# A change to a kernel

A Trainium2 kernel in Tile for eight cores. Each change is traced through the code before it is run; then its result is given, and at the end why.

## The inputs

From the reference program:

~~~python
D_MODEL = 1024
BATCH = 1
SEQ = 2048
DEPTH = 1
EPS = 1e-6
GLA_HEADS = 4
GLA_DK = 48
GLA_DV = 96
GLA_QK_WIDTH = GLA_HEADS * GLA_DK
GLA_WIDTH = GLA_HEADS * GLA_DV
GLA_RANK = 16
GLA_GATE_NORM = 16.0
GLA_CHUNK = 64
FOX_HEADS = 6
FOX_DH = 64
FOX_WIDTH = FOX_HEADS * FOX_DH
FOX_BLOCK = 128
MEM_LEN = 256
MEM_HEADS = 4
MEM_DH = 64
MEM_WIDTH = MEM_HEADS * MEM_DH
MIX_WIDTH = GLA_WIDTH + FOX_WIDTH + MEM_WIDTH
IN_SPLITS = (GLA_QK_WIDTH, GLA_QK_WIDTH, GLA_WIDTH, GLA_RANK, GLA_WIDTH,
             FOX_WIDTH, FOX_WIDTH, FOX_WIDTH, FOX_HEADS, FOX_WIDTH,
             MEM_WIDTH, MEM_WIDTH)
IN_COLS = sum(IN_SPLITS)
kernel_name = "hymba_gla_fox_memory_block"
_drawn_inputs = setup_float32
def setup_float32(seed: int = 0) -> dict:
    key = jax.random.key(0)
    ks = jax.random.split(key, 14)
    f32 = jnp.float32
    nrm = lambda k, s: jax.random.normal(k, s, f32)
    return {
        "x": nrm(ks[0], (BATCH, SEQ, D_MODEL)),
        "mem": nrm(ks[1], (BATCH, MEM_LEN, D_MODEL)),
        "norm_g": 1.0 + 0.02 * nrm(ks[2], (DEPTH, D_MODEL)),
        "w_in": nrm(ks[3], (DEPTH, D_MODEL, IN_COLS)) * D_MODEL ** -0.5,
        "w_alpha_up": nrm(ks[4], (DEPTH, GLA_RANK, GLA_QK_WIDTH)) * GLA_RANK ** -0.5,
        "b_alpha": 0.1 * nrm(ks[5], (DEPTH, GLA_QK_WIDTH)),
        "b_forget": 2.0 + 0.5 * nrm(ks[6], (DEPTH, FOX_HEADS)),
        "gla_norm_g": 1.0 + 0.02 * nrm(ks[7], (DEPTH, GLA_DV)),
        "mem_norm_g": 1.0 + 0.02 * nrm(ks[8], (DEPTH, D_MODEL)),
        "w_mem_kv": nrm(ks[9], (DEPTH, D_MODEL, 2 * MEM_WIDTH)) * D_MODEL ** -0.5,
        "w_out": nrm(ks[10], (DEPTH, MIX_WIDTH, D_MODEL)) * MIX_WIDTH ** -0.5,
        "final_norm_g": 1.0 + 0.02 * nrm(ks[11], (D_MODEL,)),
    }
def setup_float32(seed=0):
    import zlib
    import numpy as np
    out = dict(_drawn_inputs(seed))
    spreads = {}
    factors = {'norm_g': 3.728,
     'b_alpha': 3.483,
     'gla_norm_g': 8.0,
     'mem_norm_g': 8.0,
     'final_norm_g': 2.829}
    for name, (base, spread) in spreads.items():
        noise = np.random.default_rng([zlib.crc32(name.encode()), seed]).standard_normal(out[name].shape)
        drawn = base * np.exp(spread * noise) if base else spread * noise
        out[name] = __import__('jax').numpy.asarray(drawn.astype(out[name].dtype))
    for name, factor in factors.items():
        out[name] = (out[name] * factor).astype(out[name].dtype)
    return out
def setup_inputs():
    return {k: jnp.asarray(v).astype(jnp.bfloat16) for k, v in setup_float32(0).items()}
~~~

## The kernel

This version passes the check below. Parts that the changes do not touch are left out, as marked.

~~~python
import ml_dtypes
# ... lines 2 to 7 stand in the diff
ALU = mybir.AluOpType
X = mybir.AxisListType.X
NEG = -1.0e30
EPS = 1e-6
# ... lines 12 to 18 stand in the diff
    for r in range(8):
# ... lines 20 to 25 stand in the diff
    kb = np.zeros((8, 2), np.int64)
    for R in range(8):
        kb[R, 0] = R
        kb[R, 1] = 15 - R
    pre = np.zeros((96, 96), np.float32)
    for a in range(96):
        for b in range(96):
            if a % 6 == b % 6 and kb[a // 12, (a // 6) % 2] < kb[b // 12, (b // 6) % 2]:
                pre[a, b] = 1.0
    tri = np.triu(np.ones((128, 128), np.float32))
    i = np.arange(128)
    tri_nat = np.where(i[None, :] <= i[:, None], 0.0, NEG)
    tri_t = np.where(i[:, None] <= i[None, :], 0.0, NEG)
    gm = ((i[:, None] <= i[None, :]) & (i[:, None] // 64 == i[None, :] // 64)).astype(np.float32)
    hot = np.zeros((128, 3, 128), np.float32)
    for a in range(3):
        hot[a, a] = 1.0
    cb = np.concatenate([np.eye(128), tri_nat, tri_t, gm, hot.reshape(128, 384)], 1)
    cf = np.zeros((128, 128 + 96), np.float32)
    cf[:, :128] = tri
    cf[:96, 128:] = pre
    bf = ml_dtypes.bfloat16
    return ptab, krow.reshape(8, 3, 12288).astype(bf), drow.astype(bf), cb.astype(bf), cf
def kernel(tc, ins, outs):
    nc = tc.nc
    groups = [list(range(8))]
    ptab_d, krow_d, drow_d, cb_d, cf_d = (
        nc.inline_tensor(t, name=n) for t, n in zip(_tables(), ("c_ptab", "c_krow", "c_drow", "c_cb", "c_cf")))
    x_d, mem_d, w_d = ins["x"][0], ins["mem"][0], ins["w_in"][0]
    wo_d, wm_d, wa_d = ins["w_out"][0], ins["w_mem_kv"][0], ins["w_alpha_up"][0]
    out_d = outs[0][0]
    pid_sp = nc.sync.partition_id()
    pid_gp = nc.gpsimd.partition_id()
    pid_dv = nc.vector.partition_id()
    why = "pid is 0..7, so (8 + R - pid) is 1..15 and its bit 3 is 0 or 1"
    def later(eng, pid, R, n):
        return eng.snap(nc.s_assert_within((8 + R - pid) >> 3, 0, 1, skip_runtime_bounds_check_because=why) * n)
    nc.scalar.preload_act_table_set("natural_log_exp_and_others")
    with tc.sbuf_pool(name="cst", bufs=1) as cp, tc.sbuf_pool(name="wk", bufs=2) as wk, \
         tc.psum_pool(name="big", bufs=2) as pbig, tc.psum_pool(name="mm", bufs=2) as pmm, \
         tc.psum_pool(name="pv", bufs=1) as ppv:
        def T(name, shape, dt=BF):
# ... lines 68 to 88 stand in the diff
        wv = w_d.rearrange("(k p) n -> p k n", p=128)
        def w(k, c0, c1):
            if c0 < 1552:
                return W0[:, k, c0:c1]
# ... lines 93 to 129 stand in the diff
        nc.vector.memset(mhalf[:], -0.5)
        zrow = T("zrow", [1, 512])
# ... lines 132 to 146 stand in the diff
            h = wk.tile([128, 1024], BF, name="b2k", bufs=3)
            nc.vector.scalar_tensor_tensor(out=h[:], in0=src, scalar=rs[:], in1=gb, op0=ALU.mult, op1=ALU.mult)
            pt = pmm.tile([128, 8, 128], BF, name="mm")
            for k in range(8):
                nc.tensor.transpose(pt[:, k, :], h[:, k * 128:(k + 1) * 128], ident)
            nc.vector.tensor_copy(dstT[:, :, u * 128:(u + 1) * 128], pt[:])
        for u in range(2):
            norm_T(x_sb[:, u, :], gbc, hT, u, "x")
        def proj_n(ps, c0, c1, u):
            for k in range(8):
                mm(ps, hT[:, k, u * 128:(u + 1) * 128], w(k, c0, c1), k == 0, k == 7)
# ... lines 158 to 172 stand in the diff
        nc.scalar.activation(nz[:], nz[:], ACT.Exp)
# ... lines 174 to 200 stand in the diff
        cloc = T("cloc", [96, 128], F32)
        nc.vector.tensor_copy(cloc[:], psc[0:96, 0:128])
        psp = small()
        mm(psp[0:96, 0:2], cf[0:96, 128:224], cloc[:, 126:128], True, True)
        ctot = T("ctot", [96, 1], F32)
        nc.vector.tensor_copy(ctot[:], psp[0:96, 1:2])
        nc.vector.tensor_scalar(out=cloc[:], in0=cloc[:], scalar1=ctot[:], scalar2=-1.0, op0=ALU.add, op1=ALU.mult)
        c3 = T("c3", [96, 3, 128])
        r1 = T("r1", [96, 128], F32)
        nc.vector.tensor_copy(c3[:, 0, :], cloc[:])
# ... lines 211 to 225 stand in the diff
        qAv = qA[0:64, :, :, :].rearrange("p u (a j) q -> p u a j q", j=2)
        for j in range(2):
            for u in range(2):
                s = ps[j * 64:(j + 1) * 64, 0:3, u * 128:(u + 1) * 128]
                if j:
                    nc.scalar.activation(qAv[:, u, :, j, :], s, ACT.Copy, scale=0.125)
                else:
                    nc.vector.tensor_scalar(out=qAv[:, u, :, j, :], in0=s, scalar1=0.125, scalar2=None, op0=ALU.mult)
        qT = qA[:].rearrange("p u h q -> p (u h q)")
        glrT = T("glrT", [17, 256])
        nc.vector.memset(glrT[:], 1.0)
        ps = small()
# ... lines 238 to 244 stand in the diff
            nc.gpsimd.tensor_copy(wqk[:, k:k + 4, :, 0:48], W0[:, k:k + 4, 0:384].rearrange("p k (h c) -> p k h c", h=8))
        def wpair(k, i):
            return wqk[:, k, 2 * i:2 * i + 2, :].rearrange("p h c -> p (h c)")
        tmpf = T("tmpf", [128, 6, 512], F32)
        gz, ga, rst, gb, eb_, enb_ = (tmpf[:, i, :] for i in range(6))
        eb = eb_.rearrange("p (a c) -> p a c", a=2)
        enb = enb_.rearrange("p (a c) -> p a c", a=2)
        psz = small()
        for pr in range(2):
            mm(psz[:, pr * 256:(pr + 1) * 256], wa_sb[:, 2 * pr:2 * pr + 2, :].rearrange("p h c -> p (h c)"), glrT[:], True, True)
        nc.scalar.copy(gz, psz[:])
        nc.vector.scalar_tensor_tensor(out=ga, in0=gz, scalar=-1.0, in1=gz, op0=ALU.mult, op1=ALU.min)
        nc.scalar.activation(ga, ga, ACT.Exp)
        nc.scalar.activation(ga, ga, ACT.Ln, bias=1.0)
        nc.vector.scalar_tensor_tensor(out=gz, in0=gz, scalar=0.0, in1=ga, op0=ALU.min, op1=ALU.subtract)
        nc.gpsimd.memset(rst, 1.0)
        nc.gpsimd.memset(rst.rearrange("p (n c) -> p n c", c=64)[:, :, 0:1], 0.0)
        nc.vector.tensor_tensor_scan(out=gb, data0=rst, data1=gz, initial=0.0, op0=ALU.mult, op1=ALU.add)
        nc.scalar.activation(eb_, gb, ACT.Exp, scale=1.0 / 16)
        nc.scalar.activation(enb_, gb, ACT.Exp, scale=-1.0 / 16)
        qd = T("qd", [128, 2, 256])
        kd = T("kd", [128, 2, 256])
        ps = small()
        for pr in range(2):
            for k in range(8):
                mm(ps[:, pr * 256:(pr + 1) * 256], wpair(k, 2 + pr), hT[:, k, :], k == 0, k == 7)
        nc.vector.tensor_tensor(out=kd[:].rearrange("p a c -> p (a c)"), in0=ps[:], in1=enb_, op=ALU.mult)
        gv = T("gv", [128, 2, 384])
        ps = big()
        for u in range(2):
            proj_n(ps[:, u, 0:384], 384, 768, u)
        nc.scalar.copy(gv[:], ps[:, :, 0:384])
        ps = small()
        for pr in range(2):
            for k in range(8):
                mm(ps[:, pr * 256:(pr + 1) * 256], wpair(k, pr), hT[:, k, :], k == 0, k == 7)
        nc.vector.scalar_tensor_tensor(out=qd[:].rearrange("p a c -> p (a c)"), in0=ps[:], scalar=48.0 ** -0.5, in1=eb_, op0=ALU.mult, op1=ALU.mult)
        kdn = T("kdn", [128, 2, 2, 128])
        pt = pmm.tile([128, 2, 2, 128], BF, name="mm")
        for pr in range(2):
            for u in range(2):
                nc.tensor.transpose(pt[:, pr, u, :], kd[:, pr, u * 128:(u + 1) * 128], ident)
        nc.vector.tensor_copy(kdn[:], pt[:])
        dec = T("dec", [128, 2, 2, 2], F32)
        nc.vector.tensor_copy(dec[:], eb.rearrange("p a (u c t) -> p a u c t", u=2, c=2)[:, :, :, :, 63])
        kvc = T("kvc", [128, 2, 2, 2, 96], F32)
        for cc in range(2):
            ps = big()
            for u in range(2):
                for pr in range(2):
                    mm(ps[:, u, pr * 192:(pr + 1) * 192], kdn[cc * 64:(cc + 1) * 64, pr, u, :],
                       gv[cc * 64:(cc + 1) * 64, u, pr * 192:(pr + 1) * 192], True, True)
            for j in range(2):
                pp = slice(j * 64, (j + 1) * 64)
                nc.vector.tensor_tensor(
                    out=kvc[pp, :, cc, :, :],
                    in0=ps[pp, :, 0:384].rearrange("p u (a v) -> p u a v", a=2)[:, :, :, j * 96:(j + 1) * 96],
                    in1=dec[pp, :, :, cc].rearrange("p a u -> p u a").unsqueeze(3).to_broadcast([64, 2, 2, 96]), op=ALU.mult)
        gxf = T("gxf", [128, 2, 98], F32)
        gx = gxf[:].bitcast(BF)
        for u in range(2):
            for pr in range(2):
# ... lines 307 to 359 stand in the diff
            return q_sel[:, R, h * 128:(h + 1) * 128]
        mst = T("mst", [128, 6], F32)
        msel = T("msel", [128, 6, 8], F32)
# ... lines 363 to 379 stand in the diff
                mm(dg[:, i, :], qA[:, i % 2, 2 * hp + i // 2, :], kD[:, i % 2, 2 * hp + i // 2, :], False, i == 3, skip_group_check=True)
# ... lines 381 to 387 stand in the diff
            nc.vector.tensor_scalar(out=mc[:, hs, 0:2], in0=mn[:, :, hs].rearrange("p u h -> p h u"), scalar1=-1.0, scalar2=None, op0=ALU.mult)
            nc.vector.tensor_copy(mc[:, hs, 2], mc[:, hs, 0])
            pr_ = small()
# ... lines 391 to 397 stand in the diff
        def o_at(h, u):
            return oA[h // 3][:, h % 3, u, :]
        def pass2_sel(hp):
            dg = pmm.tile([128, 4, 128], F32, name="mm")
            mm(dg[:], ident, trit.unsqueeze(1).to_broadcast([128, 4, 128]), True, False, skip_group_check=True)
            for i in range(4):
                mm(dg[:, i, :], kD[:, i % 2, 2 * hp + i // 2, :], qA[:, i % 2, 2 * hp + i // 2, :], False, i == 3, skip_group_check=True)
            pdg = wk.tile([128, 4, 128], BF, name="pdg")
            nc.scalar.activation(pdg[:], dg[:], ACT.Exp)
            for h in (2 * hp, 2 * hp + 1):
                se = pbig.tile([128, 8, 128], F32, name="big")
                for R in range(8):
                    mm(se[:, R, :], ksel(R, h), qsel(R, h), True, True)
                pse = wk.tile([128, 8, 128], BF, name="p1k", bufs=3)
# ... lines 412 to 418 stand in the diff
                mm(o_at(h, i % 2), pdg[:, i, :], v_loc[:, i % 2, h, :], False, False, skip_group_check=True)
        def pass2_st(hp):
            for h in (2 * hp, 2 * hp + 1):
                st = pbig.tile([128, 8, 128], F32, name="big")
                for R in range(8):
                    mm(st[:, R, :], K_all[:, R, h * 128:(h + 1) * 128], qA[:, 1, h, :], True, True)
                pst = wk.tile([128, 8, 128], BF, name="p1k", bufs=3)
                nc.scalar.activation(pst[:], st[:], ACT.Exp)
                for R in range(8):
                    mm(o_at(h, 1), pst[:, R, :], v_all[:, R, h * 65:(h + 1) * 65], False, False, skip_group_check=True)
        def fox_out(u):
            for b in range(2):
                rc = wk.tile([128, 3], F32, name="rcf")
                nc.vector.reciprocal(rc[:], oA[b][:, :, u, 64])
                for j in range(3):
                    c0 = 384 + (b * 3 + j) * 64
                    nc.vector.scalar_tensor_tensor(out=mixed[:, u, c0:c0 + 64], in0=oA[b][:, j, u, 0:64], scalar=rc[:, j:j + 1], in1=gate[:, u, c0:c0 + 64], op0=ALU.mult, op1=ALU.mult)
        mixed = T("mixed", [128, 2, 1024])
        def mem_attention():
            mv = T("mv", [128, 2, 4, 65])
            nc.gpsimd.memset(mv[:], 2.0)
            ptv = pmm.tile([128, 2, 4, 64], BF, name="mm")
            for mb in range(2):
                for h in range(4):
                    nc.tensor.transpose(ptv[:, mb, h, :], mk_all[0:64, 4 + h, mb * 128:(mb + 1) * 128], ident[0:64, 0:64])
# ... lines 444 to 446 left out
            for hp in range(2):
                ps = pbig.tile([128, 4, 256], F32, name="big")
                for i in range(4):
                    mm(ps[:, i, :], mq[0:64, 2 * hp + i // 2, i % 2, :], mk_all[0:64, 2 * hp + i // 2, :], True, True)
                s = slice(4 * hp, 4 * hp + 4)
                nc.vector.tensor_reduce(out=mmx[:, s], in_=ps[:], axis=X, op=ALU.max)
                nc.vector.tensor_scalar(out=mmc[:, s], in0=mmx[:, s], scalar1=-1.0, scalar2=None, op0=ALU.mult)
                pr_ = small()
                for i in range(4):
                    mm(pr_[0:1, i * 128:(i + 1) * 128], mmc[:, 4 * hp + i:4 * hp + i + 1], ident, True, True)
                nc.vector.tensor_copy(mq[64:65, 2 * hp:2 * hp + 2, :, :], pr_[0:1, :].rearrange("p (h u q) -> p h u q", h=2, u=2))
            for hp in range(2):
                ps = pbig.tile([128, 4, 256], F32, name="big")
                for i in range(4):
                    mm(ps[:, i, :], mk_all[:, 2 * hp + i // 2, (i % 2) * 128:(i % 2 + 1) * 128], mq[:, 2 * hp + i // 2, :, :], True, True)
                pm_ = wk.tile([128, 4, 256], BF, name="p1k", bufs=3)
                nc.scalar.activation(pm_[:], ps[:], ACT.Exp)
                om = pmm.tile([128, 2, 2, 65], F32, name="mm")
                clear(om[:].rearrange("p a b c -> p (a b c)"), 260)
                for h in range(2):
                    for u in range(2):
                        for mb in range(2):
                            mm(om[:, u, h, :], pm_[:, 2 * h + mb, u * 128:(u + 1) * 128], mv[:, mb, 2 * hp + h, :], False, False, skip_group_check=True)
                rc = wk.tile([128, 2, 2], F32, name="rcm")
                nc.vector.reciprocal(rc[:], om[:, :, :, 64])
                for u in range(2):
                    for j in range(2):
# ... lines 474 to 480 stand in the diff
                    for pr in range(2):
                        mm(ps[:, (u * 2 + pr) * 128:(u * 2 + pr + 1) * 128], kd[j * 64:j * 64 + 48, pr, u * 128:(u + 1) * 128], qd[j * 64:j * 64 + 48, pr, u * 128:(u + 1) * 128], True, True)
                nc.vector.tensor_tensor(out=attT[:, :, j::2, :], in0=ps[:].rearrange("p (u a q) -> p u a q", u=2, a=2),
                                        in1=gmask.unsqueeze(1).unsqueeze(1).to_broadcast([128, 2, 2, 128]), op=ALU.mult)
            Sf = tmpf[:].rearrange("p a b -> p (a b)")
            S = Sf.rearrange("p (b f) -> p b f", b=16)
# ... lines 487 to 496 stand in the diff
            Sb = T("Sb", [128, 2, 2, 2, 96])
            nc.gpsimd.tensor_copy(Sb[:, :, 0, :, :], S0[:].rearrange("p u (a v) -> p u a v", a=2))
            for u in range(2):
                for pr in range(2):
                    nc.vector.scalar_tensor_tensor(out=Sb[:, u, 1, pr, :], in0=S0[:, u, pr * 96:(pr + 1) * 96], scalar=dec[:, pr, u, 0:1],
                                                   in1=kvc[:, u, 0, pr, :], op0=ALU.mult, op1=ALU.add)
            for j in range(2):
                og = pmm.tile([128, 2, 2, 96], F32, name="mm")
                clear(og[:].rearrange("p a b c -> p (a b c)"), 384)
                for u in range(2):
                    for pr in range(2):
                        h = 2 * pr + j
                        mm(og[:, u, pr, :], attT[:, u, h, :], gv[:, u, h * 96:(h + 1) * 96], False, False, skip_group_check=True)
                        for cc in range(2):
                            mm(og[cc * 64:(cc + 1) * 64, u, pr, :], qd[j * 64:j * 64 + 48, pr, u * 128 + cc * 64:u * 128 + (cc + 1) * 64],
                               Sb[j * 64:j * 64 + 48, u, cc, pr, :], False, False, skip_group_check=True)
                sq = wk.tile([128, 2, 384], F32, name="th", bufs=1)[:, 0, :].rearrange("p (a v) -> p a v", a=4)
                nc.scalar.activation(sq, og[:].rearrange("p u a v -> p (u a) v"), ACT.Square)
                gs = wk.tile([128, 4], F32, name="gs")
                nc.vector.tensor_reduce(out=gs[:], in_=sq, axis=X, op=ALU.add)
                nc.vector.tensor_scalar(out=gs[:], in0=gs[:], scalar1=1.0 / 96, scalar2=EPS, op0=ALU.mult, op1=ALU.add)
                nc.gpsimd.tensor_tensor(out=gs[:], in0=gs[:], in1=mhalf[:, 0:4], op=ALU.pow)
                for u in range(2):
                    for pr in range(2):
                        c0 = (2 * pr + j) * 96
                        nc.vector.scalar_tensor_tensor(out=mixed[:, u, c0:c0 + 96], in0=og[:, u, pr, :], scalar=gs[:, 2 * u + pr:2 * u + pr + 1], in1=gate[:, u, c0:c0 + 96], op0=ALU.mult, op1=ALU.mult)
        for k in (0, 4):
            nc.sync.dma_start(out=wo_sb[:, k:k + 4, :], in_=wo_d.rearrange("(k p) n -> p k n", p=128)[:, k:k + 4, :])
        fin = [W2[:], arena[:].rearrange("p (r d) -> p r d", r=8)]
        def tail(u):
            pt = pmm.tile([128, 8, 128], BF, name="mm")
            for k in range(8):
                nc.tensor.transpose(pt[:, k, :], mixed[:, u, k * 128:(k + 1) * 128], ident)
            mT = wk.tile([128, 8, 128], BF, name="b2k", bufs=3)
            nc.vector.tensor_copy(mT[:], pt[:])
            po = big()
            for c in range(2):
                mm(po[:, c, :], ident, x_sb[:, u, c * 512:(c + 1) * 512], True, False)
                for k in range(8):
                    mm(po[:, c, :], mT[:, k, :], wo_sb[:, k, c * 512:(c + 1) * 512], False, k == 7)
            pof = po[:].rearrange("p a b -> p (a b)")
            junk = wk.tile([128, 1024], BF, name="b2k", bufs=3)
            ss = wk.tile([128, 1], F32, name="ssf")
            nc.scalar.activation(junk[:], pof, ACT.Square, accum_out=ss[:])
            nc.vector.tensor_scalar(out=ss[:], in0=ss[:], scalar1=1.0 / 1024, scalar2=EPS, op0=ALU.mult, op1=ALU.add)
# ... lines 542 to 554 stand in the diff
        pass1(2)
        gla_out()
        pass2_sel(1)
        pass2_sel(2)
        fox_out(0)
        tail(0)
        for hp in range(3):
# ... lines 562 to 564 stand in the diff
~~~

## The check

Each version is built for the chip and then run in the instruction-level simulator with its race detector on. The run must end, and the outputs must be finite and agree with the reference within bounds. A version can fail by a data race, a semaphore race, a deadlock, NaN or inf, wrong values, a read of memory that it has not written, or a refusal by the build. The simulator fills memory that was never written with NaN and refuses most reads of bytes that still belong to an earlier tile. Tile gives a tile its slot at its first write; tiles of one tag take their slots in the order in which the code first writes them, while other ready work may be reordered; a deadlock over slots is found when the kernel is built.

## Change 1, to the kernel above

~~~diff
--- before.py
+++ after.py
@@ -2,6 +2,7 @@
 import numpy as np
 import concourse.bass as bass
 from concourse import mybir
+from concourse.replica_groups import get_cc_xor_peer_info
 BF = mybir.dt.bfloat16
 F32 = mybir.dt.float32
 ACT = mybir.ActivationFunctionType
@@ -12,7 +13,7 @@
 def input_shard_spec():
     return {"w_mem_kv": (None, None, ("core_a", "core_b", "hbm"))}
 def _tables():
-    ptab = np.zeros((8, 128, 16), np.float32)
+    ptab = np.zeros((8, 128, 32), np.float32)
     krow = np.zeros((8, 3, 8, 2, 768), np.float32)
     krow[:, 0, :, 0] = 1.0
     krow[:, 1, :, 1] = 1.0
@@ -20,6 +21,8 @@
         for R in range(8):
             ptab[r, :, R] = 0.0 if R < r else NEG
             ptab[r, :, 8 + R] = 0.0 if R > r else NEG
+            ptab[r, :, 16 + R] = 1.0 if R < r else 0.0
+            ptab[r, :, 24 + R] = 1.0 if R > r else 0.0
         krow[r, 2, r, 1] = NEG
     drow = np.zeros((3, 1536), np.float32)
     drow[0] = 1.0
@@ -68,21 +71,29 @@
             return cp.tile(shape, dt, name=name)
         def mm(o, l, r, start, stop, **k):
             return nc.tensor.matmul(o, l, r, start=start, stop=stop, **k)
+        def after(dma, ins):
+            tc.add_manual_dep(dma.ins, ins.ins.name, mybir.DependencyInfo(mybir.DependencyClass.Sync, mybir.DependencyReason.DATA), reason="transfer order")
         def small():
             return pmm.tile([128, 512], F32, name="mm")
         def big():
             return pbig.tile([128, 2, 512], F32, name="big")
+        wo_sb = T("wo_sb", [128, 8, 1024])
+        warm = wo_sb[:, 7, 0:512]
+        nc.vector.memset(warm, 0.0)
+        for i in range(14):
+            ps = pbig.tile([128, 2, 512], F32, name="big")
+            mm(ps[:, 0, :], warm[:, 0:128], warm, True, True)
         x_sb = T("x_sb", [128, 2, 1024])
         nc.sync.dma_start(out=x_sb[:, 0, :], in_=x_d[bass.ds(pid_sp * 128, 128), :])
         nc.sync.dma_start(out=x_sb[:, 1, :], in_=x_d[bass.ds(1920 - pid_sp * 128, 128), :])
-        cb = T("cb", [128, 896])
-        nc.scalar.dma_start(out=cb[:], in_=cb_d[:, :])
-        ident, trin, trit, gmask = (cb[:, i * 128:(i + 1) * 128] for i in range(4))
         arena = T("arena", [128, 8192])
         g3 = arena[0:3, 2048:3072]
         for i, n in enumerate(("norm_g", "mem_norm_g")):
             nc.scalar.dma_start(out=g3[i:i + 1, :], in_=ins[n][:, :])
         nc.scalar.dma_start(out=g3[2:3, :], in_=ins["final_norm_g"][:].unsqueeze(0))
+        cb = T("cb", [128, 896])
+        nc.scalar.dma_start(out=cb[:], in_=cb_d[:, :])
+        ident, trin, trit, gmask = (cb[:, i * 128:(i + 1) * 128] for i in range(4))
         W0 = T("W0", [128, 8, 1552])
         W1 = T("W1", [128, 8, 774])
         W2 = T("W2", [128, 8, 1024])
@@ -93,37 +104,39 @@
             if c0 < 2326:
                 return W1[:, k, c0 - 1552:c1 - 1552]
             return W2[:, k, c0 - 2326:c1 - 2326]
-        def load_w(c0, c1):
+        def load_w(c0, c1, behind=None):
             for k in (0, 4):
-                nc.sync.dma_start(out=w(slice(k, k + 4), c0, c1), in_=wv[:, k:k + 4, c0:c1])
+                d = nc.sync.dma_start(out=w(slice(k, k + 4), c0, c1), in_=wv[:, k:k + 4, c0:c1])
+                if behind is not None:
+                    after(d, behind)
         load_w(1936, 2326)
+        load_w(1552, 1936)
         bf_bc = T("bf_bc", [128, 6])
-        nc.scalar.dma_start(out=bf_bc[:], in_=ins["b_forget"][0].partition_broadcast(128))
+        nc.gpsimd.dma_start(out=bf_bc[:], in_=ins["b_forget"][0].partition_broadcast(128))
         cf = T("cf", [128, 224], F32)
-        nc.scalar.dma_start(out=cf[:], in_=cf_d[:, :])
-        load_w(1552, 1936)
-        ptab = T("ptab", [128, 2, 8], F32)
+        nc.gpsimd.dma_start(out=cf[:], in_=cf_d[:, :])
+        wa_sb = T("wa_sb", [17, 4, 64])
+        nc.gpsimd.memset(wa_sb[:], 0.0)
+        nc.gpsimd.dma_start(out=wa_sb[0:16, :, 0:48], in_=wa_d.rearrange("r (h c) -> r h c", h=4))
+        nc.gpsimd.dma_start(out=wa_sb[16:17, :, 0:48], in_=ins["b_alpha"].rearrange("r (h c) -> r h c", h=4))
+        load_w(1168, 1552)
+        K_all = T("K_all", [128, 8, 1536])
+        Kf = K_all[:].rearrange("p r f -> p (r f)")
+        kD = T("kD", [128, 2, 6, 128])
+        kDf = kD[:].rearrange("p u h q -> p (u h q)")
+        nc.vector.memset(Kf[64:128, 0:6144], 0.0)
+        nc.gpsimd.memset(Kf[64:128, 6144:12288], 0.0)
+        nc.gpsimd.memset(kDf[64:128, :], 0.0)
+        nc.sync.dma_start(out=Kf[64:67, :], in_=krow_d[bass.ds(pid_sp, 1), :, :].rearrange("a p f -> (a p) f"))
+        nc.sync.dma_start(out=kDf[64:67, :], in_=drow_d[:, :])
+        ptab = T("ptab", [128, 4, 8], F32)
         nc.sync.dma_start(out=ptab[:].rearrange("p a b -> p (a b)"), in_=ptab_d[bass.ds(pid_sp, 1), :, :].rearrange("a p f -> (a p) f"))
-        wa_sb = T("wa_sb", [17, 4, 64])
-        nc.vector.memset(wa_sb[:], 0.0)
-        nc.scalar.dma_start(out=wa_sb[0:16, :, 0:48], in_=wa_d.rearrange("r (h c) -> r h c", h=4))
-        nc.scalar.dma_start(out=wa_sb[16:17, :, 0:48], in_=ins["b_alpha"].rearrange("r (h c) -> r h c", h=4))
-        load_w(1168, 1552)
         load_w(0, 784)
         hT = arena[:, 0:2048].rearrange("p (k n) -> p k n", k=8)
         memT = arena[:, 2048:4096].rearrange("p (k n) -> p k n", k=8)
         mem_sb = arena[:, 4096:6144].rearrange("p (u d) -> p u d", u=2)
         gbc, mgbc = arena[:, 6144:7168], arena[:, 7168:8192]
         gfbc = T("gfbc", [128, 1024])
-        nc.sync.dma_start(out=mem_sb, in_=mem_d.rearrange("(u p) d -> p u d", p=128))
-        wm_sb = T("wm_sb", [128, 8, 64])
-        nc.sync.dma_start(out=wm_sb[:], in_=wm_d.rearrange("(k p) n -> p k n", p=128))
-        load_w(784, 1168)
-        load_w(2710, 2966)
-        load_w(2326, 2710)
-        load_w(2966, 3222)
-        gn_bc = T("gn_bc", [128, 96])
-        nc.sync.dma_start(out=gn_bc[:], in_=ins["gla_norm_g"][0].partition_broadcast(128))
         eps_t = T("eps_t", [128, 1], F32)
         nc.vector.memset(eps_t[:], EPS)
         mhalf = T("mhalf", [128, 8], F32)
@@ -132,15 +145,19 @@
         nc.vector.memset(zrow[:], 0.0)
         def clear(ps, n):
             mm(ps, zrow[:, 0:128], zrow[:, 0:n], True, False, skip_group_check=True)
-        for i, dst in enumerate((gbc, mgbc, gfbc[:])):
+        def spread(i, dst):
             ps = big()
             for c in range(2):
                 mm(ps[:, c, :], cb[0:3, 512 + i * 128:640 + i * 128], g3[:, c * 512:(c + 1) * 512], True, True)
             nc.scalar.copy(dst, ps[:].rearrange("p a b -> p (a b)"))
+        spread(0, gbc)
         def norm_T(src, gb, dstT, u, tag):
             junk = wk.tile([128, 1024], BF, name="b2k", bufs=3)
             ss = wk.tile([128, 1], F32, name="ss" + tag)
-            nc.scalar.activation(junk[:], src, ACT.Square, accum_out=ss[:])
+            if u:
+                nc.vector.scalar_tensor_tensor(out=junk[:], in0=src, scalar=1.0, in1=src, op0=ALU.mult, op1=ALU.mult, accum_out=ss[:])
+            else:
+                nc.scalar.activation(junk[:], src, ACT.Square, accum_out=ss[:])
             rs = wk.tile([128, 1], F32, name="rs" + tag)
             nc.scalar.activation(rs[:], ss[:], ACT.Ln, bias=eps_t[:], scale=1.0 / 1024)
             nc.scalar.activation(rs[:], rs[:], ACT.Exp, scale=-0.5)
@@ -158,15 +175,20 @@
         def proj_t(ps, c0, c1):
             for k in range(8):
                 mm(ps, w(k, c0, c1), hT[:, k, :], k == 0, k == 7)
-        v_loc = T("v_loc", [128, 2, 6, 65])
-        nc.vector.memset(v_loc[:], 2.0)
+        v_all = T("v_all", [128, 8, 780])
+        lf_all = T("lf_all", [128, 8, 12], F32)
+        gxaf = T("gxaf", [128, 8, 196], F32)
+        mk_all = T("mk_all", [65, 8, 256])
+        scope = tc.collective(replica_groups=groups, shared_outs=[lf_all[:], K_all[0:64, :, :], v_all[:], gxaf[:], mk_all[0:64, :, :]], sems=5)
+        ag = scope.__enter__()
+        def allgather(i, dst, src):
+            inc = ag.remote_dma_broadcast_einops(dst, src, remote_sem=ag.sems[i], repeat="R p f -> S p R f")
+            ag.wait_inc(ag.sems[i], inc, acquire=[dst])
         zf = T("zf", [128, 2, 6], F32)
-        ps = big()
-        for u in range(2):
-            proj_n(ps[:, u, 0:390], 1936, 2326, u)
-        nc.vector.tensor_tensor(out=zf[:], in0=ps[:, :, 384:390], in1=bf_bc[:].unsqueeze(1).to_broadcast([128, 2, 6]), op=ALU.add)
-        for u in range(2):
-            nc.scalar.copy(v_loc[:, u, :, 0:64], ps[:, u, 0:384].rearrange("p (h d) -> p h d", h=6))
+        ps = small()
+        for u in range(2):
+            proj_n(ps[:, u * 8:u * 8 + 6], 2320, 2326, u)
+        nc.vector.tensor_tensor(out=zf[:], in0=ps[:, 0:16].rearrange("p (u a) -> p u a", u=2)[:, :, 0:6], in1=bf_bc[:].unsqueeze(1).to_broadcast([128, 2, 6]), op=ALU.add)
         zf2 = zf[:].rearrange("p u h -> p (u h)")
         nz = T("nz", [128, 12], F32)
         nc.vector.scalar_tensor_tensor(out=nz[:], in0=zf2, scalar=-1.0, in1=zf2, op0=ALU.mult, op1=ALU.min)
@@ -174,27 +196,34 @@
         nc.scalar.activation(nz[:], nz[:], ACT.Ln, bias=1.0)
         lf = T("lf", [128, 12], F32)
         nc.vector.scalar_tensor_tensor(out=lf[:], in0=zf2, scalar=0.0, in1=nz[:], op0=ALU.min, op1=ALU.subtract)
-        lf_all = T("lf_all", [128, 8, 12], F32)
-        v_all = T("v_all", [128, 8, 780])
-        K_all = T("K_all", [70, 8, 1536])
-        def allgather(dst, src):
-            with tc.collective(replica_groups=groups, shared_outs=[dst], sems=1) as cc:
-                (recv,) = cc.sems
-                inc = cc.remote_dma_broadcast_einops(dst, src, remote_sem=recv, repeat="R p f -> S p R f")
-                cc.wait_inc(recv, inc, acquire=[dst])
-        allgather(lf_all[:], lf[:])
-        allgather(v_all[:], v_loc[:].rearrange("p u h d -> p (u h d)"))
-        kD = T("kD", [70, 2, 6, 128])
+        allgather(0, lf_all[:], lf[:])
         ps = pbig.tile([128, 4, 256], F32, name="big")
         for hp in range(3):
             proj_t(ps[:, hp, :], 1552 + hp * 128, 1552 + (hp + 1) * 128)
         kDv = kD[0:64, :, :, :].rearrange("p u (a j) q -> p u a j q", j=2)
         for j in range(2):
             for u in range(2):
-                (nc.scalar.copy if j else nc.vector.tensor_copy)(
+                k_done = (nc.scalar.copy if j else nc.vector.tensor_copy)(
                     kDv[:, u, :, j, :], ps[j * 64:(j + 1) * 64, 0:3, u * 128:(u + 1) * 128])
-        kDf = kD[:].rearrange("p u h q -> p (u h q)")
-        allgather(K_all[0:64, :, :], kDf[0:64, :])
+        allgather(1, K_all[0:64, :, :], kDf[0:64, :])
+        v_loc = T("v_loc", [128, 2, 6, 65])
+        nc.gpsimd.memset(v_loc[:, :, :, 64:65], 2.0)
+        ps = big()
+        for u in range(2):
+            proj_n(ps[:, u, 0:384], 1936, 2320, u)
+        for u in range(2):
+            v_done = (nc.scalar.copy if u else nc.vector.tensor_copy)(v_loc[:, u, :, 0:64], ps[:, u, 0:384].rearrange("p (h d) -> p h d", h=6))
+        allgather(2, v_all[:], v_loc[:].rearrange("p u h d -> p (u h d)"))
+        load_w(784, 1168, k_done)
+        d = nc.sync.dma_start(out=mem_sb, in_=mem_d.rearrange("(u p) d -> p u d", p=128))
+        after(d, v_done)
+        wm_sb = T("wm_sb", [128, 8, 64])
+        nc.sync.dma_start(out=wm_sb[:], in_=wm_d.rearrange("(k p) n -> p k n", p=128))
+        load_w(2326, 2710)
+        load_w(2710, 2966)
+        load_w(2966, 3222)
+        gn_bc = T("gn_bc", [128, 96])
+        nc.sync.dma_start(out=gn_bc[:], in_=ins["gla_norm_g"][0].partition_broadcast(128))
         psc = small()
         lfa = lf_all[:].rearrange("p r f -> p (r f)")
         mm(psc[0:96, 0:128], lfa, cf[:, 0:128], True, True)
@@ -211,15 +240,12 @@
         nc.vector.tensor_tensor(out=r1[:], in0=cloc[:], in1=c3[:, 0, :], op=ALU.subtract)
         nc.vector.tensor_copy(c3[:, 1, :], r1[:])
         nc.vector.tensor_tensor(out=c3[:, 2, :], in0=r1[:], in1=c3[:, 1, :], op=ALU.subtract)
-        Kf = K_all[:].rearrange("p r f -> p (r f)")
-        nc.sync.dma_start(out=Kf[64:67, :], in_=krow_d[bass.ds(pid_sp, 1), :, :].rearrange("a p f -> (a p) f"))
-        nc.sync.dma_start(out=kDf[64:67, :], in_=drow_d[:, :])
         for i in range(3):
             nc.scalar.dma_start(out=Kf[67 + i:68 + i, :], in_=c3[:, i, :])
         nc.sync.dma_start(out=kDf[67:70, :], in_=Kf[67:70, bass.ds(pid_sp * 1536, 1536)])
-        qA = T("qA", [70, 2, 6, 128])
-        nc.vector.memset(qA[64:70, :, :, :], 1.0)
-        nc.vector.memset(qA[64:66, :, :, :], 0.0)
+        qA = T("qA", [128, 2, 6, 128])
+        nc.gpsimd.memset(qA[64:128, :, :, :], 1.0)
+        nc.gpsimd.memset(qA[64:66, :, :, :], 0.0)
         ps = pbig.tile([128, 4, 256], F32, name="big")
         for hp in range(3):
             proj_t(ps[:, hp, :], 1168 + hp * 128, 1168 + (hp + 1) * 128)
@@ -238,7 +264,6 @@
         for k in range(8):
             mm(ps[0:16, 0:256], w(k, 768, 784), hT[:, k, :], k == 0, k == 7)
         nc.scalar.copy(glrT[0:16, :], ps[0:16, 0:256])
-        wo_sb = T("wo_sb", [128, 8, 1024])
         wqk = wo_sb[:, 0:4, :].rearrange("p a b -> p (a b)").rearrange("p (k h c) -> p k h c", k=8, h=8)
         nc.gpsimd.memset(wqk[:, :, :, 48:64], 0.0)
         for k in (0, 4):
@@ -307,53 +332,23 @@
                 nc.vector.scalar_tensor_tensor(out=gx[:, u, pr * 96:(pr + 1) * 96], in0=kvc[:, u, 0, pr, :], scalar=dec[:, pr, u, 1:2],
                                                in1=kvc[:, u, 1, pr, :], op0=ALU.mult, op1=ALU.add)
             nc.vector.tensor_tensor(out=gxf[:, u, 96:98], in0=dec[:, :, u, 0], in1=dec[:, :, u, 1], op=ALU.mult)
-        gxaf = T("gxaf", [128, 8, 196], F32)
         gx_all = gxaf[:].bitcast(BF)
-        allgather(gxaf[:], gxf[:].rearrange("p u f -> p (u f)"))
-        for u in range(2):
-            norm_T(mem_sb[:, u, :], mgbc, memT, u, "m")
-        ps = small()
-        for k in range(8):
-            mm(ps[0:64, 0:256], wm_sb[:, k, :], memT[:, k, :], k == 0, k == 7)
-        mk_loc = T("mk_loc", [64, 256])
-        nc.scalar.copy(mk_loc[:], ps[0:64, 0:256])
-        mk_all = T("mk_all", [65, 8, 256])
-        nc.gpsimd.memset(mk_all[64:65, :, :], 1.0)
-        allgather(mk_all[0:64, :, :], mk_loc[:])
-        mq = T("mq", [65, 4, 2, 128])
-        ps = small()
-        for hp in range(2):
-            proj_t(ps[:, hp * 256:(hp + 1) * 256], 2710 + hp * 128, 2710 + (hp + 1) * 128)
-        mqv = mq[0:64, :, :, :].rearrange("p (a j) u q -> p a j (u q)", j=2)
-        psv = ps[:].rearrange("p (a n) -> p a n", a=2)
-        nc.vector.tensor_scalar(out=mqv[:, :, 0, :], in0=psv[0:64], scalar1=0.125, scalar2=None, op0=ALU.mult)
-        nc.scalar.activation(mqv[:, :, 1, :], psv[64:128], ACT.Copy, scale=0.125)
-        gate = T("gate", [128, 2, 1024])
-        for c0, g0, n in ((784, 0, 384), (2326, 384, 384), (2966, 768, 256)):
-            ps = big()
-            for u in range(2):
-                proj_n(ps[:, u, 0:n], c0, c0 + n, u)
-            th = wk.tile([128, 2, 384], F32, name="th", bufs=1)
-            nc.scalar.activation(th[:, :, 0:n], ps[:, :, 0:n], ACT.Tanh, scale=0.5)
-            nc.vector.scalar_tensor_tensor(out=gate[:, :, g0:g0 + n], in0=th[:, :, 0:n], scalar=1.0, in1=ps[:, :, 0:n], op0=ALU.add, op1=ALU.mult)
-        gnh = T("gnh", [128, 96], F32)
-        nc.vector.tensor_scalar(out=gnh[:], in0=gn_bc[:], scalar1=0.5, scalar2=None, op0=ALU.mult)
-        for u in range(2):
-            gg = gate[:, u, 0:384].rearrange("p (h v) -> p h v", h=4)
-            nc.vector.tensor_tensor(out=gg, in0=gg, in1=gnh[:].unsqueeze(1).to_broadcast([128, 4, 96]), op=ALU.mult)
-        K_sel, q_sel = W0[0:70, :, 0:768], W1[0:70, :, 0:768]
+        allgather(3, gxaf[:], gxf[:].rearrange("p u f -> p (u f)"))
+        K_sel, q_sel = W0[:, :, 0:768], W1[:, :, 0:768]
         V2 = W0[:, :, 768:1548]
-        nc.vector.tensor_copy(q_sel[:, 0, :], qT[:, 0:768])
-        nc.vector.tensor_copy(q_sel[:, 7, :], qT[:, 768:1536])
-        for R in range(1, 7):
-            nc.vector.tensor_copy(q_sel[:, R, :], qT[:, bass.ds(later(nc.vector, pid_dv, R, 768), 768)])
-        nc.gpsimd.memset(V2[:, 1:7, :], 0.0)
-        uP = [later(nc.gpsimd, pid_gp, R, 1) for R in range(7)]
-        for R in range(7):
-            nc.gpsimd.tensor_copy(K_sel[:, R, :], Kf[:, bass.ds(uP[R] * 768 + R * 1536, 768)])
-        for R in range(1, 7):
-            nc.gpsimd.tensor_copy(V2[:, R, :].rearrange("p (h u d) -> p h u d", h=6, u=2)[:, :, bass.ds(uP[R], 1), :].rearrange("p h u d -> p h (u d)"),
-                                  v_all[:, R, :].rearrange("p (u f) -> p u f", u=2)[:, bass.ds(uP[R], 1), :].rearrange("p u (h d) -> p (u h) d", h=6))
+        uV = [later(nc.vector, pid_dv, R, 768) for R in range(7)]
+        def select_qk():
+            nc.gpsimd.tensor_copy(q_sel[:, 0, :], qT[:, 0:768])
+            nc.gpsimd.tensor_copy(q_sel[:, 7, :], qT[:, 768:1536])
+            for R in range(1, 7):
+                nc.vector.tensor_copy(q_sel[:, R, :], qT[:, bass.ds(uV[R], 768)])
+            for R in range(7):
+                nc.vector.tensor_copy(K_sel[:, R, :], Kf[:, bass.ds(uV[R] + R * 1536, 768)])
+        def select_v():
+            for R in range(1, 7):
+                for u in range(2):
+                    nc.gpsimd.tensor_scalar(out=V2[:, R, u * 390:(u + 1) * 390], in0=v_all[:, R, u * 390:(u + 1) * 390],
+                                            scalar1=ptab[:, 2 + u, R:R + 1], scalar2=None, op0=ALU.mult)
         def ksel(R, h):
             return K_sel[:, R, h * 128:(h + 1) * 128] if R < 7 else K_all[:, 7, 768 + h * 128:768 + (h + 1) * 128]
         def qsel(R, h):
@@ -363,17 +358,21 @@
         mdg = T("mdg", [128, 6, 2], F32)
         mn = T("mn", [128, 2, 6], F32)
         mc = T("mc", [128, 6, 3])
-        def pass1(hp):
-            hs = slice(2 * hp, 2 * hp + 2)
+        def pass1_st(hp):
             for h in (2 * hp, 2 * hp + 1):
                 st = big()
                 for c in range(2):
                     mm(st[:, c, :], qA[:, 1, h, :], K_all[:, c * 4:(c + 1) * 4, h * 128:(h + 1) * 128], True, True)
                 nc.vector.tensor_reduce(out=mst[:, h:h + 1], in_=st[:].rearrange("p a b -> p (a b)"), axis=X, op=ALU.max)
+        def pass1(hp):
+            hs = slice(2 * hp, 2 * hp + 2)
+            for h in (2 * hp, 2 * hp + 1):
                 se = pbig.tile([128, 8, 128], F32, name="big")
                 for R in range(8):
                     mm(se[:, R, :], qsel(R, h), ksel(R, h), True, True)
                 nc.vector.tensor_reduce(out=msel[:, h, :], in_=se[:], axis=X, op=ALU.max)
+            if hp:
+                pass1_st(hp)
             dg = pmm.tile([128, 4, 128], F32, name="mm")
             mm(dg[:], ident, trin.unsqueeze(1).to_broadcast([128, 4, 128]), True, False, skip_group_check=True)
             for i in range(4):
@@ -381,7 +380,7 @@
             nc.vector.tensor_reduce(out=mdg[:, hs, :].rearrange("p h u -> p (h u)"), in_=dg[:], axis=X, op=ALU.max)
             tm = wk.tile([128, 2, 2, 8], F32, name="tm")
             nc.vector.tensor_tensor(out=tm[:], in0=msel[:, hs, :].unsqueeze(1).to_broadcast([128, 2, 2, 8]),
-                                    in1=ptab[:].unsqueeze(2).to_broadcast([128, 2, 2, 8]), op=ALU.add)
+                                    in1=ptab[:, 0:2, :].unsqueeze(2).to_broadcast([128, 2, 2, 8]), op=ALU.add)
             nc.vector.tensor_reduce(out=mn[:, :, hs], in_=tm[:], axis=X, op=ALU.max)
             nc.vector.tensor_tensor(out=mn[:, :, hs], in0=mn[:, :, hs], in1=mdg[:, hs, :].rearrange("p h u -> p u h"), op=ALU.max)
             nc.vector.tensor_tensor(out=mn[:, 1, hs], in0=mn[:, 1, hs], in1=mst[:, hs], op=ALU.max)
@@ -391,7 +390,7 @@
             for i in range(4):
                 h = 2 * hp + i % 2
                 mm(pr_[0:2, i * 128:(i + 1) * 128], mc[:, h, i // 2:i // 2 + 2], ident, True, True)
-            nc.vector.tensor_copy(qA[64:66, :, hs, :], pr_[0:2, :].rearrange("p (u h q) -> p u h q", u=2, h=2))
+            nc.scalar.copy(qA[64:66, :, hs, :], pr_[0:2, :].rearrange("p (u h q) -> p u h q", u=2, h=2))
             nc.vector.tensor_copy(q_sel[64:66, :, hp * 256:(hp + 1) * 256],
                                   qA[64:66, 0:1, hs, :].rearrange("p u h q -> p u (h q)").to_broadcast([2, 8, 256]))
         oA = [ppv.tile([128, 3, 2, 65], F32, name="pvA"), ppv.tile([128, 3, 2, 65], F32, name="pvB")]
@@ -412,7 +411,7 @@
                 nc.scalar.activation(pse[:], se[:], ACT.Exp)
                 mm(o_at(h, 0), pse[:, 0, :], v_all[:, 0, h * 65:(h + 1) * 65], False, False, skip_group_check=True)
                 for R in range(1, 7):
-                    mm(oA[h // 3][:, h % 3, :, :], pse[:, R, :], V2[:, R, h * 130:(h + 1) * 130], False, False, skip_group_check=True)
+                    mm(oA[h // 3][:, h % 3, :, :], pse[:, R, :], V2[:, R, :].rearrange("p (u f) -> p u f", u=2)[:, :, h * 65:(h + 1) * 65], False, False, skip_group_check=True)
                 mm(o_at(h, 1), pse[:, 7, :], v_all[:, 7, 390 + h * 65:390 + (h + 1) * 65], False, False, skip_group_check=True)
             for i in range(4):
                 h = 2 * hp + i // 2
@@ -474,7 +473,7 @@
                         c0 = 768 + (2 * hp + j) * 64
                         nc.vector.scalar_tensor_tensor(out=mixed[:, u, c0:c0 + 64], in0=om[:, u, j, 0:64], scalar=rc[:, u, j:j + 1], in1=gate[:, u, c0:c0 + 64], op0=ALU.mult, op1=ALU.mult)
         def gla_out():
-            attT = arena[:, 4096:5120].rearrange("p (u h q) -> p u h q", u=2, h=4)
+            attT = W0[:, 0::7, 768:1280].rearrange("p u (h q) -> p u h q", h=4)
             for j in range(2):
                 ps = small()
                 for u in range(2):
@@ -487,10 +486,10 @@
             nc.gpsimd.memset(S[:, 0, :], 0.0)
             for b in range(15):
                 R, u = (b, 0) if b < 8 else (15 - b, 1)
-                for pr in range(2):
-                    nc.vector.scalar_tensor_tensor(out=S[:, b + 1, pr * 96:(pr + 1) * 96], in0=S[:, b, pr * 96:(pr + 1) * 96],
-                                                   scalar=gxaf[:, R, u * 98 + 96 + pr:u * 98 + 97 + pr],
-                                                   in1=gx_all[:, R, u * 196 + pr * 96:u * 196 + (pr + 1) * 96], op0=ALU.mult, op1=ALU.add)
+                nc.vector.scalar_tensor_tensor(out=S[:, b + 1, 0:96], in0=S[:, b, 0:96], scalar=gxaf[:, R, u * 98 + 96:u * 98 + 97],
+                                               in1=gx_all[:, R, u * 196:u * 196 + 96], op0=ALU.mult, op1=ALU.add)
+                nc.gpsimd.tensor_scalar(out=S[:, b + 1, 96:192], in0=S[:, b, 96:192], scalar1=gxaf[:, R, u * 98 + 97:u * 98 + 98], scalar2=None, op0=ALU.mult)
+                nc.gpsimd.tensor_tensor(out=S[:, b + 1, 96:192], in0=S[:, b + 1, 96:192], in1=gx_all[:, R, u * 196 + 96:u * 196 + 192], op=ALU.add)
             S0 = T("S0", [128, 2, 192], F32)
             nc.gpsimd.tensor_copy(S0[:, 0, :], Sf[:, bass.ds(pid_gp * 192, 192)])
             nc.gpsimd.tensor_copy(S0[:, 1, :], Sf[:, bass.ds(2880 - pid_gp * 192, 192)])
@@ -542,13 +541,57 @@
             nc.gpsimd.tensor_tensor(out=ss[:], in0=ss[:], in1=mhalf[:, 0:1], op=ALU.pow)
             yo = wk.tile([128, 1024], BF, name="b2k", bufs=3)
             nc.vector.scalar_tensor_tensor(out=yo[:], in0=pof, scalar=ss[:], in1=gfbc[:], op0=ALU.mult, op1=ALU.mult)
-            allgather(fin[u], yo[:])
+            for arm in tc.SwitchCoreId([mybir.EngineType.Pool]):
+                r = arm.logical % 8
+                to = get_cc_xor_peer_info(arm.logical, r, node_id_4=arm.node_id_4)
+                fc.remote_dma(fin[u][:, r, :], yo[:], remote_sem=fc.sems[u], pid=to.peer_pid, routing_id=to.peer_routing_id, dma_engine_mask=to.peer_dma_mask)
+                if r == 0:
+                    total = sum(get_cc_xor_peer_info(arm.logical + i, i, node_id_4=arm.node_id_4).peer_dma_mask.bit_count() for i in range(8))
+                    fc.wait_inc(fc.sems[u], total, acquire=[fin[u]])
             for R in range(8):
                 b = R if u == 0 else 15 - R
                 nc.sync.dma_start(out=out_d[b * 128:(b + 1) * 128, :], in_=fin[u][:, R, :])
         for b in range(2):
             clear(oA[b][:].rearrange("p a b c -> p (a b c)"), 390)
+        pass1_st(0)
+        select_qk()
         pass1(0)
+        spread(1, mgbc)
+        spread(2, gfbc[:])
+        for u in range(2):
+            norm_T(mem_sb[:, u, :], mgbc, memT, u, "m")
+        ps = small()
+        for k in range(8):
+            mm(ps[0:64, 0:256], wm_sb[:, k, :], memT[:, k, :], k == 0, k == 7)
+        mk_loc = T("mk_loc", [64, 256])
+        nc.scalar.copy(mk_loc[:], ps[0:64, 0:256])
+        nc.gpsimd.memset(mk_all[64:65, :, :], 1.0)
+        allgather(4, mk_all[0:64, :, :], mk_loc[:])
+        mq = T("mq", [65, 4, 2, 128])
+        ps = small()
+        for hp in range(2):
+            proj_t(ps[:, hp * 256:(hp + 1) * 256], 2710 + hp * 128, 2710 + (hp + 1) * 128)
+        mqv = mq[0:64, :, :, :].rearrange("p (a j) u q -> p a j (u q)", j=2)
+        psv = ps[:].rearrange("p (a n) -> p a n", a=2)
+        nc.vector.tensor_scalar(out=mqv[:, :, 0, :], in0=psv[0:64], scalar1=0.125, scalar2=None, op0=ALU.mult)
+        nc.scalar.activation(mqv[:, :, 1, :], psv[64:128], ACT.Copy, scale=0.125)
+        gate = T("gate", [128, 2, 1024])
+        for c0, g0, n in ((784, 0, 384), (2326, 384, 384), (2966, 768, 256)):
+            ps = big()
+            for u in range(2):
+                proj_n(ps[:, u, 0:n], c0, c0 + n, u)
+            th = wk.tile([128, 2, 384], F32, name="th", bufs=1)
+            nc.scalar.activation(th[:, :, 0:n], ps[:, :, 0:n], ACT.Tanh, scale=0.5)
+            nc.vector.scalar_tensor_tensor(out=gate[:, :, g0:g0 + n], in0=th[:, :, 0:n], scalar=1.0, in1=ps[:, :, 0:n], op0=ALU.add, op1=ALU.mult)
+        gnh = T("gnh", [128, 96], F32)
+        nc.vector.tensor_scalar(out=gnh[:], in0=gn_bc[:], scalar1=0.5, scalar2=None, op0=ALU.mult)
+        for u in range(2):
+            gg = gate[:, u, 0:384].rearrange("p (h v) -> p h v", h=4)
+            nc.gpsimd.tensor_tensor(out=gg, in0=gg, in1=gnh[:].unsqueeze(1).to_broadcast([128, 4, 96]), op=ALU.mult)
+        scope.__exit__(None, None, None)
+        fscope = tc.collective(replica_groups=groups, shared_outs=fin, sems=2, stream="final")
+        fc = fscope.__enter__()
+        select_v()
         pass1(1)
         pass2_sel(0)
         mem_attention()
@@ -562,3 +605,4 @@
             pass2_st(hp)
         fox_out(1)
         tail(1)
+        fscope.__exit__(None, None, None)
~~~

### Trace

**Step 1, hunk walk.**
- Import: `get_cc_xor_peer_info`.
- `ptab` widens to 32 columns holding 0/1 masks.
- `wo_sb` moves up; 14 warm matmuls take tag "big". `cb` moves.
- `load_w` gains `behind`. `bf_bc`, `cf` and `wa_sb` load from GpSimd. `K_all` and `kD` grow to 128 partitions, with memsets and the constant rows loaded early.
- `spread` replaces the gain loop; only gain 0 runs early. `norm_T` uses a Vector square for u=1.
- One five-semaphore scope replaces the five separate allgather scopes. The forget projection splits from v; late loads follow `k_done` and `v_done`.
- `qA` grows to 128 partitions. Memory, gate and V selection code moves after `pass1(0)`. `select_v` multiplies by masks and V2's layout becomes (u h d).
- `pass1_st` splits out. `attT` moves into `W0`. Half of the GLA scan goes to GpSimd.
- `tail` sends through `fc.remote_dma` in a second scope over `fin`.

**Step 2, warm-up.** `nc.vector.memset(warm, 0.0)` writes `wo_sb[:, 7, 0:512]` before the matmuls read it. Each output is [128,512] fp32, one 2 KiB bank. Tile "big" is 4 KiB, two slots, four banks; "mm" has two banks and "pv" two, total eight. No warm tile has a reader, so slots recycle through trips 0, 7 and 13. `wqk` later uses `wo_sb[:, 0:4]`, and the `wo_d` load overwrites all eight rows after those reads.

**Step 3, contraction over 128 rows.** Could rows 70 to 127 hold NaN? `K_all` rows 64:128 are zeroed in columns 0:6144 by Vector and 6144:12288 by GpSimd, which is all 8*1536 columns. `kDf[64:128, :]` is zeroed too. `qA[64:128]` is 1.0, then `qA[64:66]` is 0. Rows 64:67 come from `krow` and `drow`, rows 67:70 from `c3`. Rows 70:128 contribute 1*0. `K_sel` and `q_sel` copy all 128 partitions from these. Finite and exact.

**Step 4, gain rows.** `g3` lives in `arena[0:3, 2048:3072]`, inside `memT` (2048:4096). Gains 1 and 2 are now spread late. Is `g3` overwritten first? `hT` covers 0:2048, `mem_sb` 4096:6144, `gbc` 6144:7168. The first `memT` write is in `norm_T(mem_sb...)`, placed after `spread(2, gfbc[:])`. The order holds by Tile's tracked accesses.

**Step 5, early selection over weights.** `select_qk` overwrites `W0[:, :, 0:768]` and `W1[:, :, 0:768]` while the gates are not yet projected. The gate reads `W0` columns 784:1168, disjoint. GLA q, k and v (0:768), fox q (1168:1552) and fox k/v in `W1` were read earlier in program order. The forget slice is `W1` 768:774, untouched. `select_v` writes 768:1548, which does overlap the gate, but stands after the gate loop.

**Step 6, V selection.** Take r=3. For R=1, `ptab[:, 2, 1]` is 1 and `ptab[:, 3, 1]` is 0, so only u=0 survives; `uV` is (8+1-3)>>3 = 0, selecting q and K of u=0. For R=3 both masks are 0, and K carries NEG in row 66. For R=6, u=1 survives and `uV` gives offset 768. The read `[:, :, h*65:(h+1)*65]` over (u f) gives [128,2,65], matching `oA[h // 3][:, h % 3, :, :]`. R=0 and 7 use `v_all` directly.

**Step 7, pass1 order.** `pass1_st(0)` and `select_qk()` precede `pass1(0)`, so rows 64:66 are still 0 when the maxima are taken. `pass1_st(1)` runs inside `pass1(1)` before the heads 2 and 3 rows are written; heads 0 and 1 alone were changed. The new `nc.scalar.copy(qA[64:66...` reads PSUM and writes SBUF, legal for ScalarE. Each `st` and `se` tile is reduced before two more "big" tiles are needed.

**Step 8, new GpSimd operands.** `select_v`, the scan half and the gate scaling have only SBUF operands (`v_all`, `ptab`, `gxaf`, `S`, `gnh`). The Trainium skill's GPSIMD reference says consecutive Pool instructions are no barrier between Q7 cores; these are lane-wise, and Tile adds the waits. The scan's trip 0 reads the zeroed `S[:, 0, :]`, trip 7 reads R=7 u=0, trip 14 has b=14, R=1, u=1 and writes `S[:, 15, :]`: 16*192 = 3072, the size of `tmpf`.

**Step 9, Vector square.** `scalar_tensor_tensor(... accum_out=ss[:])` forms x*x and must sum it. Both inputs are the same tile, so no quadrant split. The Trainium skill does not give this instruction's accumulator reduction; the sum is the natural reading.

**Step 10, first scope.** Five semaphores, one broadcast and one `wait_inc` each, so no increment of one gather can satisfy another. `K_all[0:64]` is shared; local writes during the scope go to rows 67:70 only. The order of sends and waits is the same on each core, and no send depends on a later gather. The manual edges hold late loads behind `k_done` and `v_done`, whose inputs were loaded earlier on the queue, so no cycle forms.

**Step 11, second scope.** `fin` is `W2` and all of `arena`, opened after the last `hT`, `memT`, `mgbc` and `W2` reads. A later local `arena` write would race with peers; the old `attT` was one. It is now `W0[:, 0::7, 768:1280]`, rows 0 and 7, while V2 uses rows 1 to 6 and `K_sel` stops at column 768. Disjoint.

**Step 12, final send.** With `r = arm.logical % 8`, the peer is `logical` xor `r`: core 5 sends to 0, core 7 to 0, core 0 to itself. Only r==0 waits, for the mask counts of eight senders (`arm.logical + i`, i), which match the sends. Each u has its own semaphore, and no other core waits for an `fc.remote_dma` send from core 0, so a hang is unlikely.

**Step 13, the other cores.** Cores 1 to 7 still copy `fin[u]` to `out_d`. Their `fin[0]` is `W2`, loaded only to column 896 of 1024 (3222-2326), so columns 896:1024 were never written. Their output copies would hold weights and NaN. If the check compares every core's copy, this fails. The design gathers deliberately to core 0, which makes sense only if the result is taken from there; the printed lines do not say.

**Step 14, weighing.** On core 0 every traced path closes. The riskiest new access is the remote write into `fin` on core 0; `fc.wait_inc(fc.sems[u], total, acquire=[fin[u]])` closes it, along with the move of `attT`. The open risks are the unused copies on cores 1 to 7, then the accumulator reading in step 9. The forecast is that it passes, with moderate confidence.

Verdict before the run: it passes the check (chance of passing: 66 in 100).

### Result

The version read memory that it had not written, or went out of bounds.

~~~text
concourse.bass_interp.WorkerFailure: Worker process crashed during simulation: 2 (exit code 1), 3 (exit code 1), 4 (exit code 1), 5 (exit code 1), 6 (exit code 1), 7 (exit code 1), 8 (exit code 1)
Worker 2 raised RuntimeError: Attempt to read data for sbuf tensor W2_157 (id: 12) accessed memory that's partially uninitialized
(The other workers' errors are in this exception's `raised`, and on stderr.)
~~~

## Trying a fix

Step 13 found this: `W2_157` in Worker 2's line is its `fin[0]`, and crashed workers 2 to 8 are likely cores 1 to 7. The `out_d` copies run everywhere, so every core must receive both `fin` buffers. Broadcasting replaces the faulty sends; the second scope stays.

~~~diff
--- before.py
+++ after.py
@@ -542,11 +542,6 @@
             yo = wk.tile([128, 1024], BF, name="b2k", bufs=3)
             nc.vector.scalar_tensor_tensor(out=yo[:], in0=pof, scalar=ss[:], in1=gfbc[:], op0=ALU.mult, op1=ALU.mult)
-            for arm in tc.SwitchCoreId([mybir.EngineType.Pool]):
-                r = arm.logical % 8
-                to = get_cc_xor_peer_info(arm.logical, r, node_id_4=arm.node_id_4)
-                fc.remote_dma(fin[u][:, r, :], yo[:], remote_sem=fc.sems[u], pid=to.peer_pid, routing_id=to.peer_routing_id, dma_engine_mask=to.peer_dma_mask)
-                if r == 0:
-                    total = sum(get_cc_xor_peer_info(arm.logical + i, i, node_id_4=arm.node_id_4).peer_dma_mask.bit_count() for i in range(8))
-                    fc.wait_inc(fc.sems[u], total, acquire=[fin[u]])
+            inc = fc.remote_dma_broadcast_einops(fin[u], yo[:], remote_sem=fc.sems[u], repeat="R p f -> S p R f")
+            fc.wait_inc(fc.sems[u], inc, acquire=[fin[u]])
             for R in range(8):
                 b = R if u == 0 else 15 - R
~~~

Each core now receives all eight rows of both `fin` buffers, including `W2` columns 896:1024, and its copies to `out_d` wait for the count. The call has the form of the first scope's gathers, with one semaphore per `u`. No local write to `W2` or `arena` follows the scope's opening. The remaining risk is a second fault, in ordering or values, that the crash hid; passing is likelier than not. Chance of passing: 82 in 100.

The patched version passed the check.

The run confirms that filling both `fin` buffers on all cores cures the fault for the check; it was not run on a chip. It gives up the gather to core 0 alone. "every core must receive both `fin` buffers" is too strong: `fin[1]` is `arena`, which local writes fill in full. Nothing shows the "faulty sends" to be at fault in themselves: the message reports a read, and it is the copies on the cores that receive nothing. The `out_d` loop, limited to core 0, is another place to mend, untested here.

## Why change 1 failed

The check refuses most reads of bytes that nothing has written on the core that reads them, a `dma_start`'s included, whatever use is made of the result. The rule comes from the check's description. Before the change, `allgather(fin[u], yo[:])` protected the `out_d` copies by filling all of `fin[u]` on each core, the columns 896:1024 of `W2` included.

On a chip. Only the checker objects to this; by the code and the pages no harm to the result on a chip follows (not run).

The trace in hindsight. Step 13 held the fault and let it go. It made failure depend on "If the check compares every core's copy". That was the wrong condition: the `dma_start` from `fin[u][:, R, :]` with u = 0 fails when it executes on cores 1 to 7, whatever becomes of `out_d`. The printed `fin = [W2[:], ...]`, the `load_w` ranges and the ungated output loop were enough.

Step 14 then closed "every traced path" on core 0 alone and kept cores 1 to 7 as an open risk, yet forecast a pass.

Step 12 says "Only r==0 waits". By default `fc.wait_inc` executes nothing: it declares a count, and later accesses to `fin[u]` wait. The join pads the other arms up to the largest count, which gives them an order but no data.

The accumulator reading of step 9 is supported: the patched version keeps that line, and its outputs agree with the reference.

To carry over. When a gather to all cores becomes a send to one core, check every read of the destination that still runs on the other cores, and count which of its columns local writes have filled; an unused result does not excuse a read of unwritten memory in this check.
